# A change to a kernel

A Trainium2 kernel in Tile. Each change is traced through the code before it is run; then its result is given, and at the end why.

## The inputs

From the reference program:

~~~python
D_MODEL = 1024
BATCH = 1
SEQ = 512
DEPTH = 4
DEC_BATCH = 1
DEC_SEQ = 64
PAST_LEN = 256
CHUNK = 64
N_MIXERS = 3
N_A = (DEPTH + 2) // 3
N_B = (DEPTH + 1) // 3
N_C = DEPTH // 3
NORM_EPS = 1e-6
NEG_INF = -1e30
A_HEADS = 8
A_HEAD_DIM = D_MODEL // A_HEADS
A_WIDTH = A_HEADS * A_HEAD_DIM
A_BAND_CHUNKS = 9
A_REACH = (A_BAND_CHUNKS - 1) * CHUNK
A_REL_CLIP = 128
B_HEADS = 16
B_KV_HEADS = 4
B_HEAD_DIM = D_MODEL // B_HEADS
B_GROUP = B_HEADS // B_KV_HEADS
B_WIDTH = B_HEADS * B_HEAD_DIM
B_KV_WIDTH = B_KV_HEADS * B_HEAD_DIM
B_WINDOW = 128
B_BAND_CHUNKS = B_WINDOW // CHUNK + 1
B_REACH = B_WINDOW
C_HEADS = 16
C_NOPE = 64
C_ROPE = 32
C_QK = C_NOPE + C_ROPE
C_V = 64
C_Q_LORA = 512
C_KV_LORA = 256
C_WIDTH = C_HEADS * C_V
C_QBLOCK = 128
ROPE_THETA = 10000.0
kernel_name = 'hybrid_stream_encoder_step'
~~~

The reference program's inputs, by name, type and shape:

~~~text
x_prompt: float32 [1, 512, 1024]
x_sample: float32 [1, 64, 1024]
cache_a_k: float32 [2, 1, 256, 8, 128]
cache_a_v: float32 [2, 1, 256, 8, 128]
cache_b_k: float32 [1, 1, 128, 4, 64]
cache_b_v: float32 [1, 1, 128, 4, 64]
cache_c_kv: float32 [1, 1, 256, 256]
cache_c_kr: float32 [1, 1, 256, 32]
a_norm: float32 [2, 1024]
a_w_in: float32 [2, 1024, 4096]
a_q_norm: float32 [2, 128]
a_k_norm: float32 [2, 128]
a_rel_bias: float32 [2, 8, 257]
a_w_out: float32 [2, 1024, 1024]
b_norm: float32 [1, 1024]
b_w_in: float32 [1, 1024, 2560]
b_q_norm: float32 [1, 64]
b_k_norm: float32 [1, 64]
b_sinks: float32 [1, 16]
b_w_out: float32 [1, 1024, 1024]
c_norm: float32 [1, 1024]
c_w_in: float32 [1, 1024, 1824]
c_q_a_norm: float32 [1, 512]
c_w_qb: float32 [1, 512, 1536]
c_kv_a_norm: float32 [1, 256]
c_w_kvb: float32 [1, 256, 2048]
c_q_norm: float32 [1, 96]
c_k_norm: float32 [1, 96]
c_w_out: float32 [1, 1024, 1024]
~~~

## The kernel

This version passes the check below. Parts that the changes do not touch are left out, as marked.

~~~python
from contextlib import ExitStack
import numpy as np
import concourse.bass as bass
import concourse.tile as tile
from concourse import mybir
from concourse._compat import with_exitstack
F32 = mybir.dt.float32
F32R = mybir.dt.float32r
BF16 = mybir.dt.bfloat16
I32 = mybir.dt.int32
AF = mybir.ActivationFunctionType
ALU = mybir.AluOpType
AX = mybir.AxisListType.X
PSUM = bass.MemoryType.PSUM
D = 1024
KD = 8
SEQ = 512
DEC = 64
TOK = SEQ + DEC
PAST = 256
EPS = 1e-6
NEG = -1e30
TT = [(0, 128), (128, 128), (256, 128), (384, 128), (512, 64)]
HALF = TOK // 2
WT = 2 * TOK + DEC
MAGIC = float(0x5F3759DF)
@with_exitstack
def encoder_step(ctx: ExitStack, tc: tile.TileContext, I, O):
    nc = tc.nc
    V, S, G, PE = nc.vector, nc.scalar, nc.gpsimd, nc.tensor
    ld = nc.sync.dma_start
    const = ctx.enter_context(tc.tile_pool(name="const", bufs=1))
    big = ctx.enter_context(tc.tile_pool(name="big", bufs=2))
    wp = ctx.enter_context(tc.tile_pool(name="wp", bufs=9))
    work = ctx.enter_context(tc.tile_pool(name="work", bufs=2))
    tiny = ctx.enter_context(tc.tile_pool(name="tiny", bufs=6))
    ps = ctx.enter_context(tc.tile_pool(name="ps", bufs=2, space=PSUM))
    def sb(n, tag, bufs=None, dt=F32, pool=work):
        return pool.tile([128, n], dt, tag=tag, name=tag, bufs=bufs)
    def ps_mm():
        return ps.tile([128, 512], F32, tag="mm", name="mm", bufs=3)
    def ps_s():
        return ps.tile([128, 512], F32, tag="s", name="s", bufs=2)
    def ps_t():
        return ps.tile([128, 512], F32, tag="t", name="t", bufs=2)
    def ps_o():
        return ps.tile([128, 512], F32, tag="o", name="o", bufs=1)
    def v3(ap, n):
        return ap.rearrange("p (a b) -> p a b", b=n)
    def v4(ap, m, n):
        return ap.rearrange("p (a b c) -> p a b c", b=m, c=n)
    def bc(ap, *shape):
        return ap.to_broadcast(list(shape))
    ident = sb(128, "ident", pool=const)
# ... lines 55 to 60 left out
    def load_x(pool, src):
        x.clear()
        for t, (t0, tn) in enumerate(TT):
            xt = sb(D, f"x{t}", pool=pool)
            ld(xt[:tn], src[t0 : t0 + tn, :])
            x.append(xt)
    def col(src, n, tag, parts=128):
        c = sb(n, tag, pool=const)
        ld(c[:parts], src)
        return c
    def rstd(ss, tn, n, inv, eng=None):
        E = eng or V
        v = sb(n, "nv", pool=tiny)[:tn]
        y = sb(n, "ny", pool=tiny)[:tn]
        a = sb(n, "na", pool=tiny)[:tn]
        if isinstance(inv, list):
            for lo, hi, f in inv:
                E.tensor_scalar(out=v[:, lo:hi], in0=ss[:, lo:hi], scalar1=f, scalar2=EPS, op0=ALU.mult, op1=ALU.add)
        else:
            E.tensor_scalar(out=v, in0=ss, scalar1=inv, scalar2=EPS, op0=ALU.mult, op1=ALU.add)
        E.tensor_scalar(out=y.bitcast(I32), in0=v.bitcast(I32), scalar1=-0.5, scalar2=MAGIC, op0=ALU.mult, op1=ALU.add)
        for _ in range(3):
            E.tensor_tensor(out=a, in0=y, in1=y, op=ALU.mult)
            E.scalar_tensor_tensor(out=a, in0=a, scalar=-0.5, in1=v, op0=ALU.mult, op1=ALU.mult)
            E.scalar_tensor_tensor(out=y, in0=a, scalar=1.5, in1=y, op0=ALU.add, op1=ALU.mult)
        return y
    def split(h, l, src, eng=None):
        S.activation(h, src, AF.Copy)
        (eng or G).tensor_tensor(out=l, in0=src, in1=h.bitcast(F32), op=ALU.subtract)
    def load_w(srcs, n):
        w = sb(512, "ws", 3, pool=wp)
        c = 0
        for s in srcs:
            m = s.shape[-1]
            ld(w[:, c : c + m], s)
            c += m
        h = sb(512, "wh", dt=F32R, pool=wp)
        l = sb(512, "wl", dt=F32R, pool=wp)
        split(h[:, :n], l[:, :n], w[:, :n])
        return h, l
    def load_chunk(w, cols, kn=KD):
        n = sum(c[1] for c in cols)
        return [load_w([w[128 * k : 128 * k + 128, c0 : c0 + cn] for c0, cn in cols], n) for k in range(kn)]
    def lo_at(t0, nh):
        return nh if t0 == nh - DEC else nh + DEC + t0
    def mm_tok(xT, nh, t0, tn, pieces, n):
        p = ps_mm()
        last = len(pieces) - 1
        if tn == 128:
            out = p[:, :n]
            for i, (h, l) in enumerate(pieces):
                xh = xT[:, i, t0 : t0 + tn]
                xl = xT[:, i, nh + DEC + t0 : nh + DEC + t0 + tn]
                PE.matmul(out, xh, h[:, :n], start=(i == 0), stop=False)
                PE.matmul(out, xh, l[:, :n], start=False, stop=False)
                PE.matmul(out, xl, h[:, :n], start=False, stop=(i == last))
            return out
        out = p[:, :n]
        for i, (h, l) in enumerate(pieces):
            xs = xT[:, i, nh - DEC : nh + DEC]
            PE.matmul(out, xs, h[:, :n], start=(i == 0), stop=False)
            PE.matmul(out, xs, l[:, :n], start=False, stop=(i == last))
        lo = sb(512, "lo", 1)[:64, :n]
        S.activation(lo, out[64:128], AF.Copy)
        V.tensor_tensor(out=lo, in0=out[0:64], in1=lo, op=ALU.add)
        return lo
    def tr(out, in_, rows, perm=None):
        PE.transpose(out, in_, (perm or ident)[:rows, :rows])
    def hl_evac(dst_h, dst_l, src, gcol, n, tn):
        tmp = v3(sb(512, "hl", 2)[:, : n * 128], 128)[:, :, :tn]
        V.tensor_tensor(out=tmp, in0=src, in1=bc(gcol.unsqueeze(2), 128, n, tn), op=ALU.mult)
        split(dst_h, dst_l, tmp)
    def norm(t, gcol, xT):
        t0, tn = TT[t]
        ss = sb(1, "nss", pool=tiny)[:tn]
        junk = sb(D, "sq", 2, dt=BF16)[:tn]
        S.activation(junk, x[t][:tn], AF.Square, accum_out=ss)
        r = rstd(ss, tn, 1, 1.0 / D)
        for hf in range(2):
            xs = sb(512, "qs", 2)[:tn]
            V.tensor_scalar(out=xs, in0=x[t][:tn, hf * 512 : hf * 512 + 512], scalar1=r, scalar2=None, op0=ALU.mult)
            pt = v3(ps_t(), 128)
            for j in range(4):
                tr(pt[:, j, :tn], xs[:, j * 128 : j * 128 + 128], tn)
            k0 = hf * 4
            l0 = lo_at(t0, TOK)
            hl_evac(xT[:, k0 : k0 + 4, t0 : t0 + tn], xT[:, k0 : k0 + 4, l0 : l0 + tn], pt[:, :, :tn],
                    gcol[:, k0 : k0 + 4], 4, tn)
            if tn == DEC:
                V.tensor_copy(xT[:, k0 : k0 + 4, 2 * TOK : WT], xT[:, k0 : k0 + 4, TOK : TOK + DEC].bitcast(F32))
    def big_xT():
        return v3(big.tile([128, KD * WT], F32R, tag="T", name="T"), WT)
    def gates(xT, w, c0, ogs, done=None):
        pieces = load_chunk(w, [(c0, 128 * len(ogs))])
        for m, og in enumerate(ogs):
            for hf in range(2):
                cs = slice(hf * HALF, hf * HALF + HALF)
                ls = slice(TOK + DEC + cs.start, TOK + DEC + cs.stop)
                p = ps_mm()[:, :HALF]
                for k, (h, l) in enumerate(pieces):
                    wh = h[:, m * 128 : m * 128 + 128]
                    wl = l[:, m * 128 : m * 128 + 128]
                    PE.matmul(p, wh, xT[:, k, cs], start=(k == 0), stop=False)
                    PE.matmul(p, wh, xT[:, k, ls], start=False, stop=False)
                    PE.matmul(p, wl, xT[:, k, cs], start=False, stop=(k == KD - 1))
                th = sb(512, "sq", 2)[:, :HALF]
                S.activation(th, p, AF.Tanh, scale=0.5)
                g = th if done else og[:, cs]
                V.scalar_tensor_tensor(out=g, in0=th, scalar=1.0, in1=p, op0=ALU.add, op1=ALU.mult)
                if done:
                    G.tensor_tensor(out=og[:, cs], in0=og[:, cs], in1=g, op=ALU.mult)
            if done:
                done(m)
    def split_o(oT, b, src):
        S.activation(oT[:, b, :TOK], src, AF.Copy)
        for a, c in ((0, SEQ), (SEQ, TOK)):
            l0 = lo_at(a, TOK)
            G.tensor_tensor(out=oT[:, b, l0 : l0 + c - a], in0=src[:, a:c], in1=oT[:, b, a:c].bitcast(F32), op=ALU.subtract)
    def out_proj(w, oT, after):
        for nh in range(2):
            pieces = load_chunk(w, [(nh * 512, 512)])
            for t, (t0, tn) in enumerate(TT):
                p = mm_tok(oT, TOK, t0, tn, pieces, 512)
                xs = x[t][:tn, nh * 512 : nh * 512 + 512]
                V.tensor_tensor(out=xs, in0=p, in1=xs, op=ALU.add)
                after(t, nh)
    def o_evac(dst, o_ps, has_gate=False):
        if has_gate:
            V.scalar_tensor_tensor(out=dst, in0=o_ps, scalar=0.5, in1=dst, op0=ALU.mult, op1=ALU.mult)
        else:
            S.activation(dst, o_ps, AF.Copy, scale=0.5)
    def layer_a(li, xT):
        w = I["a_w_in"][li]
        with tc.tile_pool(name=f"la{li}", bufs=1, reuse_waits="tile") as lp:
# ... lines 195 to 199 left out
            def v_chunk(c):
                vt = v3(sb(5 * 512, "v", 1, pool=lp), 512)
                pieces = load_chunk(w, [(2048 + c * 512, 512)])
                for t, (t0, tn) in enumerate(TT):
                    p = mm_tok(xT, TOK, t0, tn, pieces, 512)
                    S.activation(vt[:tn, t, :], p, AF.Copy)
                    ld(O["av"][li, t0 : t0 + tn, c * 512 : c * 512 + 512], vt[:tn, t, :])
                return vt
            def qk_chunk(pr):
                pieces = load_chunk(w, [(pr * 256, 256), (1024 + pr * 256, 256)])
                qk = v3(sb(4 * TOK, "qk", 2, pool=lp), TOK)
                for t, (t0, tn) in enumerate(TT):
                    p = mm_tok(xT, TOK, t0, tn, pieces, 512)
                    sq = sb(512, "sq", 2)[:tn]
                    S.activation(sq, p, AF.Square)
                    ss = sb(4, "nss", pool=tiny)[:tn]
                    V.tensor_reduce(out=ss, in_=v3(sq, 128), axis=AX, op=ALU.add)
                    r = rstd(ss, tn, 4, 1.0 / 128)
                    qs = sb(512, "qs", 2)[:tn]
# ... lines 219 to 227 left out
            def softmax_tail(e, tot, rows):
                ri = sb(1, "ri", pool=tiny)[:rows]
                V.reciprocal(ri, tot)
                V.tensor_scalar(out=e, in0=e, scalar1=ri, scalar2=None, op0=ALU.mult)
            def attn_pair(pr, qk, vt):
# ... lines 233 to 235 left out
                R = I["a_rel"]
# ... lines 237 to 247 left out
                        sn = sb(512, "ex", 3)[:, :nk]
# ... lines 249 to 277 left out
                sn = sb(512, "ex", 3)[:, :320]
# ... lines 279 to 298 left out
                return tmps
            def gpair(pr, ogs):
                gates(xT, w, 3072 + 256 * pr, ogs, lambda m: split_o(oT, 2 * pr + m, ogs[m]))
            vt = v_chunk(0)
# ... lines 303 to 316 left out
    def layer_b(xT):
        w = I["b_w_in"][0]
        with tc.tile_pool(name="lb", bufs=1, reuse_waits="tile") as lp:
# ... lines 320 to 336 left out
            kT = v3(sb(4 * TOK, "kT", pool=lp), TOK)
# ... lines 338 to 346 left out
                sq = sb(512, "sq", 2)[:tn, :256]
                S.activation(sq, p[:, :256], AF.Square)
                S.activation(vt[:tn, t, :], p[:, 256:], AF.Copy)
                ss = sb(4, "nss", pool=tiny)[:tn]
                V.tensor_reduce(out=ss, in_=v3(sq, 64), axis=AX, op=ALU.add)
                r = rstd(ss, tn, 4, 1.0 / 64)
                qs = sb(512, "qs", 2)[:tn]
# ... lines 354 to 367 left out
                    sq = sb(512, "sq", 2)[:tn]
                    S.activation(sq, p, AF.Square)
                    ss = sb(8, "nss", pool=tiny)[:tn]
                    V.tensor_reduce(out=ss, in_=v3(sq, 64), axis=AX, op=ALU.add)
                    r = rstd(ss, tn, 8, 1.0 / 64)
                    qs = sb(512, "qs", 2)[:tn]
# ... lines 374 to 379 left out
            def sink_tail(nm, sums, sinks, n):
                d = sb(n, "sd", pool=tiny)
                V.tensor_tensor(out=d, in0=nm, in1=sinks, op=ALU.add)
                e4 = sb(n, "se", pool=tiny)
                S.activation(e4, d, AF.Exp)
                V.tensor_tensor(out=d, in0=e4, in1=sums, op=ALU.add)
                ri = sb(n, "ri", pool=tiny)
                V.reciprocal(ri, d)
                return ri
            def attn_group(g, qT):
                pb = 2 * (g % 2)
                bias = v3(sb(1024, "bb", 2, pool=lp), 256)
# ... lines 392 to 394 left out
                for t in range(4):
# ... lines 396 to 399 left out
                    exs = [v3(sb(512, "ex", 3), 256) for _ in range(2)]
# ... lines 401 to 421 left out
                    for c in range(nk // 128):
                        pt = v4(ps_t(), 2, 128)
                        for j in range(2):
                            for e in range(2):
                                tr(pt[:, e, j, :], exs[e][:, j, 128 * c : 128 * c + 128], 128)
                        pts = v4(sb(512, "pts", 2), 2, 128)
                        if c == 0:
                            S.activation(pts, pt, AF.Copy)
                        else:
                            V.tensor_copy(pts, pt)
                        ptl.append(pts)
                    for c, pts in enumerate(ptl):
                        for e in range(2):
                            PE.matmul(po[64 * e : 64 * e + 64, t % 2, :, :], vt[:, c0 + c, 64 * g : 64 * g + 64], pts[:, e, :, :],
                                      start=(c == 0), stop=(c == len(ptl) - 1))
                    if t % 2 == 1:
                        for j in range(2):
                            cs = slice(128 * (t - 1), 128 * (t + 1))
                            o_evac(v3(tmps[j][:, cs], 128), po[:, :, j, :])
                bs = v3(sb(384, "bs", 1, pool=lp), 192)
                ld(bs, I["bbias_s"][2 * g : 2 * g + 2].rearrange("j p c -> p j c"))
                s = v3(ps_s()[:, :384], 192)
                nm = sb(2, "nm", pool=tiny)
                sums = sb(2, "tot", pool=tiny)
                sn = v3(sb(512, "ex", 3)[:, :384], 192)
                ex = sn
                for j in range(2):
                    for e in range(2):
                        r = slice(64 * e, 64 * e + 64)
                        q = qT[r, pb + j, SEQ:TOK]
                        PE.matmul(s[r, j, 0:128], q, kc[r, g, :], start=True, stop=True)
                        PE.matmul(s[r, j, 128:192], q, kT[r, g, SEQ:TOK], start=True, stop=True)
                for j in range(2):
                    V.tensor_tensor_reduce(out=sn[:, j, :], in0=s[:, j, :], in1=bs[:, j, :], scale=-1.0,
                                           scalar=nsks[:, 2 * g + j : 2 * g + j + 1], op0=ALU.add, op1=ALU.min,
                                           accum_out=nm[:, j : j + 1])
                    S.activation(ex[:, j, :], sn[:, j, :], AF.Exp, bias=nm[:, j : j + 1], scale=-1.0, accum_out=sums[:, j : j + 1])
                ri = sink_tail(nm, sums, sks[:, 2 * g : 2 * g + 2], 2)
                for j in range(2):
                    V.tensor_scalar(out=ex[:, j, :], in0=ex[:, j, :], scalar1=ri[:, j : j + 1], scalar2=None, op0=ALU.mult)
                pt = v4(ps_t(), 2, 128)
                for j in range(2):
                    tr(pt[:, 0, j, :], ex[:, j, 0:128], 128)
                    tr(pt[:64, 1, j, :], ex[:, j, 128:192], 128)
                pts = v4(sb(512, "pts", 2), 2, 128)
                S.activation(pts[:, 0], pt[:, 0], AF.Copy)
                S.activation(pts[:64, 1], pt[:64, 1], AF.Copy)
                po = v3(ps_o()[:, :128], 64)
                for e in range(2):
                    r = slice(64 * e, 64 * e + 64)
                    PE.matmul(po[r], vc[:, 64 * g : 64 * g + 64], pts[:, 0, :, r], start=True, stop=False)
                for e in range(2):
                    r = slice(64 * e, 64 * e + 64)
                    PE.matmul(po[r], vt[:64, 4, 64 * g : 64 * g + 64], pts[:64, 1, :, r], start=False, stop=True)
                for j in range(2):
                    o_evac(tmps[j][:, SEQ:], po[:, j, :])
                return tmps
            def gpair(g, ogs):
                gates(xT, w, 1536 + 256 * g, ogs, lambda m: split_o(oT, 2 * g + m, ogs[m]))
            qT = q_chunk(0)
            og0 = attn_group(0, qT)
            qT1 = q_chunk(1)
            og1 = attn_group(1, qT)
            gpair(0, og0)
            og2 = attn_group(2, qT1)
            gpair(1, og1)
            og3 = attn_group(3, qT1)
            gpair(2, og2)
            gpair(3, og3)
        return oT
    def layer_c(xT):
        w = I["c_w_in"][0]
        with tc.tile_pool(name="lc", bufs=1, reuse_waits="tile") as lp:
            scale = 96 ** -0.5
            qag = col(I["c_q_a_norm"][0].rearrange("(k p) -> p k", p=128), 4, "qag")
            kvg = sb(256, "kvg", pool=lp)
            ld(kvg, I["c_kv_a_norm"].to_broadcast([128, 256]))
            qgc = sb(1, "cqg", pool=const)
            kgc = sb(1, "ckg", pool=const)
            for g, nm in ((qgc, "c_q_norm"), (kgc, "c_k_norm")):
                V.memset(g[:96], 1.0)
                ld(g[:64], I[nm][0, :64].rearrange("(p o) -> p o", o=1))
            V.tensor_scalar(out=qgc[:96], in0=qgc[:96], scalar1=scale, scalar2=None, op0=ALU.mult)
            cs = v3(sb(5 * 32, "cs", pool=lp), 32)
            sn_ = v3(sb(5 * 32, "sn_", pool=lp), 32)
            for tab, nm in ((cs, "rope_cos"), (sn_, "rope_sin")):
                ld(tab[:, 0:4], I[nm][:SEQ].rearrange("(t p) c -> p t c", p=128))
                ld(tab[:64, 4], I[nm][SEQ:])
            tabs = {}
            for nm in ("c_q_norm", "c_k_norm"):
                gb = sb(32, f"gb{nm}", pool=lp)
                ld(gb, I[nm][:, 64:96].to_broadcast([128, 32]))
                ta = v3(sb(5 * 32, f"ta{nm}", pool=lp), 32)
                tb = v3(sb(5 * 32, f"tb{nm}", pool=lp), 32)
                for (sl, rows) in ((slice(0, 4), 128), (slice(4, 5), 64)):
                    n = sl.stop - sl.start
                    V.tensor_tensor(out=ta[:rows, sl], in0=cs[:rows, sl], in1=bc(gb[:rows].unsqueeze(1), rows, n, 32), op=ALU.mult)
                    for a, b in ((0, 16), (16, 0)):
                        V.tensor_tensor(out=tb[:rows, sl, a : a + 16], in0=sn_[:rows, sl, a : a + 16],
                                        in1=bc(gb[:rows, b : b + 16].unsqueeze(1), rows, n, 16), op=ALU.mult)
                tabs[nm] = (ta, tb)
            def rope(out, y, tab, t, tn, n, E=G):
                ta, tb = tab
                t1 = v3(sb(128, "r1", 2)[:tn, : 32 * n], 32)
                t2 = v3(sb(128, "r2", 2)[:tn, : 32 * n], 32)
                E.tensor_tensor(out=t1, in0=y, in1=bc(ta[:tn, t].unsqueeze(1), tn, n, 32), op=ALU.mult)
                for a, b in ((0, 16), (16, 0)):
                    E.tensor_tensor(out=t2[:, :, a : a + 16], in0=y[:, :, b : b + 16],
                                    in1=bc(tb[:tn, t, a : a + 16].unsqueeze(1), tn, n, 16), op=ALU.mult)
                E.tensor_tensor(out=out, in0=t1, in1=t2, op=ALU.add)
            lat = big.tile([128, KD * WT], F32R, tag="T", name="T")
            cq = v3(lat[:, : 4 * 2 * TOK], 2 * TOK)
            NK = 832
            ckv = v3(lat[:, 8 * TOK : 8 * TOK + 4 * NK], 2 * NK)
            kr = v3(sb(7 * 32, "kr", pool=lp), 32)
            pieces = load_chunk(w, [(0, 512)])
            for t, (t0, tn) in enumerate(TT):
                p = mm_tok(xT, TOK, t0, tn, pieces, 512)
                ss = sb(1, "nss", pool=tiny)[:tn]
                junk = sb(512, "sq", 2)[:tn]
                S.activation(junk, p, AF.Square, accum_out=ss)
                r = rstd(ss, tn, 1, 1.0 / 512)
                c = sb(512, "qs", 2)[:tn]
                V.tensor_scalar(out=c, in0=p, scalar1=r, scalar2=None, op0=ALU.mult)
                pt = v3(ps_t(), 128)
                for j in range(4):
                    tr(pt[:, j, :tn], c[:, j * 128 : j * 128 + 128], tn)
                l0 = lo_at(t0, TOK)
                hl_evac(cq[:, :, t0 : t0 + tn], cq[:, :, l0 : l0 + tn], pt[:, :, :tn], qag, 4, tn)
            pieces = load_chunk(w, [(512, 288)])
            for t, (t0, tn) in enumerate(TT):
                p = mm_tok(xT, TOK, t0, tn, pieces, 288)
                ss = sb(2, "nss", pool=tiny)[:tn]
                junk = sb(512, "sq", 2)[:tn]
                S.activation(junk[:, :256], p[:, :256], AF.Square, accum_out=ss[:, 0:1])
                S.activation(junk[:, 256:288], p[:, 256:], AF.Square, accum_out=ss[:, 1:2])
                r = rstd(ss, tn, 2, [(0, 1, 1.0 / 256), (1, 2, 1.0 / 32)])
                c = sb(512, "qs", 2)[:tn, :256]
                V.scalar_tensor_tensor(out=c, in0=p[:, :256], scalar=r[:, 0:1], in1=kvg[:tn], op0=ALU.mult, op1=ALU.mult)
                y = sb(32, "y", 2)[:tn]
                V.tensor_scalar(out=y, in0=p[:, 256:], scalar1=r[:, 1:2], scalar2=None, op0=ALU.mult)
                kt = t if t < 4 else 6
                rope(kr[:tn, kt : kt + 1], y.unsqueeze(1), tabs["c_k_norm"], t, tn, 1)
                ld(O["ckv"][t0 : t0 + tn], c)
                ld(O["ckr"][t0 : t0 + tn], kr[:tn, kt])
                pt = v3(ps_t(), 128)
                for j in range(2):
                    tr(pt[:, j, :tn], c[:, j * 128 : j * 128 + 128], tn)
                k0 = 128 * kt
                l0 = lo_at(k0, NK)
                S.activation(ckv[:, :, k0 : k0 + tn], pt[:, 0:2, :tn], AF.Copy)
                V.tensor_tensor(out=ckv[:, :, l0 : l0 + tn], in0=pt[:, 0:2, :tn],
                                in1=ckv[:, :, k0 : k0 + tn].bitcast(F32), op=ALU.subtract)
            cst = v3(sb(512, "hl", 2), 256)
            ld(cst, I["cache_ckvT"].rearrange("(k p) t -> p k t", p=128))
            l0 = lo_at(SEQ, NK)
            split(ckv[:, :, 512:768], ckv[:, :, l0 : l0 + PAST], cst)
            ld(kr[:, 4:6], I["cache_c_kr"][0, 0].rearrange("(t p) c -> p t c", p=128))
            KT = [(128 * i, 128) for i in range(6)] + [(768, 64)]
            def q_group(g):
                pieces = load_chunk(I["c_w_qb"][0], [(384 * g, 384)], 4)
                qT = [v3(sb(2 * TOK, "q", 2, pool=lp), TOK) for _ in range(2)]
                for t, (t0, tn) in enumerate(TT):
                    p = mm_tok(cq, TOK, t0, tn, pieces, 384)
                    p3 = v3(p, 96)
                    sq = sb(512, "sq", 2)[:tn, :384]
                    S.activation(sq, p, AF.Square)
                    ss = sb(8, "nss", pool=tiny)[:tn]
                    V.tensor_reduce(out=ss[:, 0:4], in_=v3(sq, 96)[:, :, :64], axis=AX, op=ALU.add)
                    V.tensor_reduce(out=ss[:, 4:8], in_=v3(sq, 96)[:, :, 64:], axis=AX, op=ALU.add)
                    r = rstd(ss, tn, 8, [(0, 4, 1.0 / 64), (4, 8, 1.0 / 32)])
                    qs = v3(sb(512, "qs", 2)[:tn, :384], 96)
                    V.tensor_tensor(out=qs[:, :, :64], in0=p3[:, :, :64], in1=bc(r[:, 0:4].unsqueeze(2), tn, 4, 64), op=ALU.mult)
                    y = v3(sb(128, "y4", 2)[:tn], 32)
                    V.tensor_tensor(out=y, in0=p3[:, :, 64:], in1=bc(r[:, 4:8].unsqueeze(2), tn, 4, 32), op=ALU.mult)
                    rope(qs[:, :, 64:], y, tabs["c_q_norm"], t, tn, 4)
                    pt = v3(ps_t(), 128)
                    for j in range(4):
                        tr(pt[:96, j, :tn], qs[:, j, :], tn)
                    for j in range(2):
                        S.activation(qT[j][:96, :, t0 : t0 + tn], pt[:96, 2 * j : 2 * j + 2, :tn], AF.Copy, scale=qgc[:96])
                return qT
            def kv_group(g):
                pieces = load_chunk(I["c_w_kvb"][0], [(512 * g, 512)], 2)
                kT = [v3(sb(2 * NK, "k", 2, pool=lp), NK) for _ in range(2)]
                vt = [sb(7 * 128, "v", 2, pool=lp).rearrange("p (t c) -> p t c", c=128) for _ in range(2)]
                for t, (t0, tn) in enumerate(KT):
                    p = mm_tok(ckv, NK, t0, tn, pieces, 512)
                    p3 = v3(p, 128)
                    sq = sb(512, "sq", 2)[:tn, :256]
                    S.activation(v3(sq, 64), p3[:, :, :64], AF.Square)
                    ss = sb(4, "nss", pool=tiny)[:tn]
                    V.tensor_reduce(out=ss, in_=v3(sq, 64), axis=AX, op=ALU.add)
                    r = rstd(ss, tn, 4, 1.0 / 64)
                    qs = v3(sb(512, "qs", 2)[:tn, :384], 96)
                    V.tensor_tensor(out=qs[:, :, :64], in0=p3[:, :, :64], in1=bc(r.unsqueeze(2), tn, 4, 64), op=ALU.mult)
                    G.tensor_copy(qs[:, :, 64:], bc(kr[:tn, t].unsqueeze(1), tn, 4, 32))
                    for j in range(2):
                        S.activation(v3(vt[j][:tn, t, :], 64), p3[:, 2 * j : 2 * j + 2, 64:], AF.Copy)
                    pt = v3(ps_t(), 128)
                    for j in range(4):
                        tr(pt[:96, j, :tn], qs[:, j, :], tn)
                    for j in range(2):
                        V.tensor_scalar(out=kT[j][:96, :, t0 : t0 + tn], in0=pt[:96, 2 * j : 2 * j + 2, :tn], scalar1=kgc[:96],
                                        scalar2=None, op0=ALU.mult)
                return kT, vt
            cmask = sb(512, "cmask", pool=lp)
            G.memset(cmask, 0.0)
            G.memset(cmask[0:64, 448:512], NEG)
            def soft(s, n, mask):
                nm = sb(1, "nm", pool=tiny)
                ex = sb(512, "ex", 3)[:, :n]
                tot = sb(1, "tot", pool=tiny)
                if mask:
                    V.tensor_tensor_reduce(out=ex, in0=s, in1=cmask[:, 512 - n :], scale=-1.0, scalar=1e38,
                                           op0=ALU.add, op1=ALU.min, accum_out=nm)
                    S.activation(ex, ex, AF.Exp, bias=nm, scale=-1.0, accum_out=tot)
                else:
                    V.tensor_reduce(out=nm, in_=s, axis=AX, op=ALU.max, negate=True)
                    S.activation(ex, s, AF.Exp, bias=nm, accum_out=tot)
                ri = sb(1, "ri", pool=tiny)
                V.reciprocal(ri, tot)
                V.tensor_scalar(out=ex, in0=ex, scalar1=ri, scalar2=None, op0=ALU.mult)
                return ex
            def attn_pair(blk, qT, kT, vt):
                tmp, has = og[blk], blk < 4
                po = ps_o()
                for t in range(4):
                    nk = 128 * (t + 1)
                    ptl = []
                    for e in range(2):
                        s = ps_s()[:, :nk]
                        PE.matmul(s, qT[:96, e, 128 * t : 128 * t + 128], kT[:96, e, :nk], start=True, stop=True)
                        ex = soft(s, nk, True)
                        pt = ps_t()[:, :nk]
                        for c in range(t + 1):
                            tr(pt[:, 128 * c : 128 * c + 128], ex[:, 128 * c : 128 * c + 128], 128)
                        pts = sb(512, "pts", 2)[:, :nk]
                        S.activation(pts, pt, AF.Copy)
                        ptl.append(pts)
                    for c in range(t + 1):
                        for e in range(2):
                            PE.matmul(po[64 * e : 64 * e + 64, 128 * t : 128 * t + 128], vt[:, c, 64 * e : 64 * e + 64],
                                      ptl[e][:, 128 * c : 128 * c + 128], start=(c == 0), stop=(c == t))
                o_evac(tmp[:, :SEQ], po, has)
                s = ps_s()[:, :320]
                for e in range(2):
                    PE.matmul(s[64 * e : 64 * e + 64], qT[:96, e, SEQ:TOK], kT[:96, e, 512:832], start=True, stop=True)
                ex = soft(s, 320, False)
                pt = v3(ps_t(), 128)
                for c, cn in ((0, 128), (1, 128), (2, 64)):
                    tr(pt[:cn, c, :], ex[:, 128 * c : 128 * c + cn], 128)
                pts = v3(sb(512, "pts", 2), 128)
                S.activation(pts[:, 0:2, :], pt[:, 0:2, :], AF.Copy)
                S.activation(pts[:64, 2, :], pt[:64, 2, :], AF.Copy)
                po = ps_o()[:, :64]
                for c, cn in ((0, 128), (1, 128), (2, 64)):
                    for e in range(2):
                        r = slice(64 * e, 64 * e + 64)
                        PE.matmul(po[r], vt[:cn, 4 + c, r], pts[:cn, c, r], start=(c == 0), stop=(c == 2))
                o_evac(tmp[:, SEQ:], po, has)
            og = [sb(TOK, "og", 8, pool=lp) for _ in range(8)]
            def attend(g, qkv):
                qT, kT, vt = qkv
                for j in range(2):
                    attn_pair(2 * g + j, qT[j], kT[j], vt[j])
            def project(g):
                qT = q_group(g)
                return (qT,) + kv_group(g)
            def gpair(b0, done=None):
                gates(xT, w, 800 + 128 * b0, og[b0 : b0 + 2], done)
            qkv = project(0)
            gpair(0)
            attend(0, qkv)
            qkv = project(1)
            gpair(2)
            attend(1, qkv)
            qkv = project(2)
            attend(2, qkv)
            qkv = project(3)
            gpair(4, lambda m: None)
            attend(3, qkv)
            oT = big_xT()
            for b in range(6):
                split_o(oT, b, og[b])
            gpair(6, lambda m: split_o(oT, 6 + m, og[6 + m]))
        return oT
    gains = {}
    for nm, n in (("a", 2), ("b", 1), ("c", 1)):
        for i in range(n):
            gains[nm, i] = col(I[f"{nm}_norm"][i].rearrange("(k p) -> p k", p=128), KD, f"ng{nm}{i}")
    layers = [("a", 0), ("b", 0), ("c", 0), ("a", 1)]
    xT = big_xT()
    with tc.tile_pool(name="xp0", bufs=1) as xp:
# ... lines 716 to 718 left out
    dp = ctx.enter_context(tc.tile_pool(name="dp", bufs=1, space=bass.MemoryType.DRAM))
    x_src = I["x"]
    for i, (kind, li) in enumerate(layers):
        if kind == "a":
            oT = layer_a(li, xT)
        elif kind == "b":
            for la in range(2):
                ld(O["ak_c"][la], I["cache_a_k"][la, 0].rearrange("t h d -> t (h d)"))
                ld(O["av_c"][la], I["cache_a_v"][la, 0].rearrange("t h d -> t (h d)"))
            for nm in ("k", "v"):
                ld(O[f"b{nm}_c"], I[f"cache_b_{nm}"][0, 0, 64:].rearrange("t h d -> t (h d)"))
            oT = layer_b(xT)
        else:
            oT = layer_c(xT)
        x_new = dp.tile([TOK, D], F32, tag=f"xd{i}", name=f"xd{i}") if i < 3 else O["y"]
        nxt = {}
        def after(t, nh):
            t0, tn = TT[t]
            if i == 3:
                ld(x_new[t0 : t0 + tn, nh * 512 : nh * 512 + 512], x[t][:tn, nh * 512 : nh * 512 + 512])
            elif nh == 1:
                if t == 0:
                    nxt["xT"] = big_xT()
                ld(x_new[t0 : t0 + tn], x[t][:tn])
                norm(t, gains[layers[i + 1]], nxt["xT"])
        with tc.tile_pool(name=f"xp{i + 1}", bufs=1, reuse_waits="tile") as xp:
# ... lines 745 to 747 left out
        xT = nxt.get("xT")
_OUTS = {
# ... lines 750 to 757 left out
    "bv_c": (64, 256),
    "ckv": (TOK, 256),
    "ckr": (TOK, 32),
}
def _constants():
# ... lines 763 to 771 left out
    inv = (np.float32(10000.0) ** (-np.arange(half, dtype=np.float32) / np.float32(half))).astype(np.float32)
    pos = np.concatenate([np.arange(SEQ), PAST + np.arange(DEC)]).astype(np.float32)
    ang = pos[:, None] * inv[None, :]
    cos, sin = np.cos(ang).astype(np.float32), np.sin(ang).astype(np.float32)
# ... lines 776 to 780 left out
        "bbias_s": np.ascontiguousarray(samp),
        "rope_cos": np.concatenate([cos, cos], 1),
        "rope_sin": np.concatenate([-sin, sin], 1),
    }
def kernel(**inputs):
    import concourse.bacc as _bacc
    from concourse.bass_utils import run_bass_kernel_spmd as _run
    a = {k: np.asarray(v) for k, v in inputs.items()}
    arrays = _constants()
    arrays["x"] = np.concatenate([a["x_prompt"][0], a["x_sample"][0]], 0)
    for nm in ("a_w_in", "a_q_norm", "a_k_norm", "a_w_out", "b_w_in", "b_q_norm", "b_k_norm", "b_sinks", "b_w_out",
               "c_w_in", "c_q_a_norm", "c_w_qb", "c_kv_a_norm", "c_w_kvb", "c_q_norm", "c_k_norm", "c_w_out",
               "a_norm", "b_norm", "c_norm", "cache_a_k", "cache_a_v", "cache_b_k", "cache_b_v", "cache_c_kr"):
        arrays[nm] = a[nm]
    arrays["a_rel"] = a["a_rel_bias"][:, :, np.clip(639 - np.arange(640), 0, 256)]
    arrays["cache_akT"] = a["cache_a_k"][:, 0].transpose(0, 2, 3, 1)
    arrays["cache_bkT"] = a["cache_b_k"][0, 0].transpose(1, 2, 0)
    arrays["cache_ckvT"] = a["cache_c_kv"][0, 0].T
    arrays = {f"in_{k}": np.ascontiguousarray(v) for k, v in arrays.items()}
    nc = _bacc.Bacc("TRN2", target_bir_lowering=False, num_devices=1)
    ins = {k[3:]: nc.dram_tensor(k, v.shape, mybir.dt.from_np(v.dtype), kind="ExternalInput").ap() for k, v in arrays.items()}
    outs = {k: nc.dram_tensor(f"out_{k}", s, F32, kind="ExternalOutput").ap() for k, s in _OUTS.items()}
    with tile.TileContext(nc, schedule_with_timeline_sim=True) as tc:
        encoder_step(tc, ins, outs)
    res = _run(nc, [arrays], core_ids=[0]).results[0]
    r = {k: np.asarray(res[f"out_{k}"]) for k in _OUTS}
    akT = r["akT"].transpose(0, 3, 1, 2)
    av = r["av"].reshape(2, TOK, 8, 128)
    ak_c = r["ak_c"].reshape(2, PAST, 8, 128)
    av_c = r["av_c"].reshape(2, PAST, 8, 128)
    bk = r["bkT"].transpose(2, 0, 1)
    bv = r["bv"].reshape(192, 4, 64)
    out = (
# ... lines 814 to 818 left out
        bv[None, None, :128],
        r["ckv"][None, None, :SEQ],
        r["ckr"][None, None, :SEQ],
        np.concatenate([ak_c, akT[:, SEQ:]], 1)[:, None],
        np.concatenate([av_c, av[:, SEQ:]], 1)[:, None],
        np.concatenate([r["bk_c"].reshape(64, 4, 64), bk[128:]], 0)[None, None],
        np.concatenate([r["bv_c"].reshape(64, 4, 64), bv[128:]], 0)[None, None],
        r["ckv"][None, None, SEQ:],
        r["ckr"][None, None, SEQ:],
    )
    return tuple(np.ascontiguousarray(o) for o in out)
~~~

## The check

Each version is built for the chip and then run in the instruction-level simulator with its race detector on. The run must end, and the outputs must be finite and agree with the reference within bounds. A version can fail by a data race, a semaphore race, a deadlock, NaN or inf, wrong values, a read of memory that it has not written, or a refusal by the build. The simulator fills memory that was never written with NaN and refuses most reads of bytes that still belong to an earlier tile. Tile gives a tile its slot at its first write; tiles of one tag take their slots in the order in which the code first writes them, while other ready work may be reordered; a deadlock over slots is found when the kernel is built.

## Change 1, to the kernel above

~~~diff
--- before.py
+++ after.py
@@ -103,24 +103,25 @@
         return [load_w([w[128 * k : 128 * k + 128, c0 : c0 + cn] for c0, cn in cols], n) for k in range(kn)]
     def lo_at(t0, nh):
         return nh if t0 == nh - DEC else nh + DEC + t0
-    def mm_tok(xT, nh, t0, tn, pieces, n):
-        p = ps_mm()
+    def mm_tok(xT, nh, t0, tn, pieces, n, p=None, c0=0, w0=0):
+        p = p or ps_mm()
         last = len(pieces) - 1
-        if tn == 128:
-            out = p[:, :n]
-            for i, (h, l) in enumerate(pieces):
+        out = p[:, c0 : c0 + n]
+        ws = slice(w0, w0 + n)
+        for i, (h, l) in enumerate(pieces):
+            if tn == 128:
                 xh = xT[:, i, t0 : t0 + tn]
                 xl = xT[:, i, nh + DEC + t0 : nh + DEC + t0 + tn]
-                PE.matmul(out, xh, h[:, :n], start=(i == 0), stop=False)
-                PE.matmul(out, xh, l[:, :n], start=False, stop=False)
-                PE.matmul(out, xl, h[:, :n], start=False, stop=(i == last))
+                PE.matmul(out, xh, h[:, ws], start=(i == 0), stop=False)
+                PE.matmul(out, xh, l[:, ws], start=False, stop=False)
+                PE.matmul(out, xl, h[:, ws], start=False, stop=(i == last))
+            else:
+                xs = xT[:, i, nh - DEC : nh + DEC]
+                PE.matmul(out, xs, h[:, ws], start=(i == 0), stop=False)
+                PE.matmul(out, xs, l[:, ws], start=False, stop=(i == last))
+        if tn == 128:
             return out
-        out = p[:, :n]
-        for i, (h, l) in enumerate(pieces):
-            xs = xT[:, i, nh - DEC : nh + DEC]
-            PE.matmul(out, xs, h[:, :n], start=(i == 0), stop=False)
-            PE.matmul(out, xs, l[:, :n], start=False, stop=(i == last))
-        lo = sb(512, "lo", 1)[:64, :n]
+        lo = sb(512, "hl", 2)[:64, :n]
         S.activation(lo, out[64:128], AF.Copy)
         V.tensor_tensor(out=lo, in0=out[0:64], in1=lo, op=ALU.add)
         return lo
@@ -501,7 +502,7 @@
             for g, nm in ((qgc, "c_q_norm"), (kgc, "c_k_norm")):
                 V.memset(g[:96], 1.0)
                 ld(g[:64], I[nm][0, :64].rearrange("(p o) -> p o", o=1))
-            V.tensor_scalar(out=qgc[:96], in0=qgc[:96], scalar1=scale, scalar2=None, op0=ALU.mult)
+            V.scalar_tensor_tensor(out=qgc[:96], in0=qgc[:96], scalar=scale, in1=kgc[:96], op0=ALU.mult, op1=ALU.mult)
             cs = v3(sb(5 * 32, "cs", pool=lp), 32)
             sn_ = v3(sb(5 * 32, "sn_", pool=lp), 32)
             for tab, nm in ((cs, "rope_cos"), (sn_, "rope_sin")):
@@ -533,7 +534,8 @@
             cq = v3(lat[:, : 4 * 2 * TOK], 2 * TOK)
             NK = 832
             ckv = v3(lat[:, 8 * TOK : 8 * TOK + 4 * NK], 2 * NK)
-            kr = v3(sb(7 * 32, "kr", pool=lp), 32)
+            kslot = [v3(sb(2 * NK, f"k{j}", pool=lp), NK) for j in range(2)]
+            vslot = [v3(sb(7 * 128, f"v{j}", pool=lp), 128) for j in range(2)]
             pieces = load_chunk(w, [(0, 512)])
             for t, (t0, tn) in enumerate(TT):
                 p = mm_tok(xT, TOK, t0, tn, pieces, 512)
@@ -561,13 +563,16 @@
                 y = sb(32, "y", 2)[:tn]
                 V.tensor_scalar(out=y, in0=p[:, 256:], scalar1=r[:, 1:2], scalar2=None, op0=ALU.mult)
                 kt = t if t < 4 else 6
-                rope(kr[:tn, kt : kt + 1], y.unsqueeze(1), tabs["c_k_norm"], t, tn, 1)
+                kr = sb(32, "kr", 2)[:tn]
+                rope(kr.unsqueeze(1), y.unsqueeze(1), tabs["c_k_norm"], t, tn, 1)
                 ld(O["ckv"][t0 : t0 + tn], c)
-                ld(O["ckr"][t0 : t0 + tn], kr[:tn, kt])
+                ld(O["ckr"][t0 : t0 + tn], kr)
                 pt = v3(ps_t(), 128)
                 for j in range(2):
                     tr(pt[:, j, :tn], c[:, j * 128 : j * 128 + 128], tn)
+                tr(pt[:32, 2, :tn], kr, tn)
                 k0 = 128 * kt
+                V.tensor_copy(kslot[0][64:96, 0, k0 : k0 + tn], pt[:32, 2, :tn])
                 l0 = lo_at(k0, NK)
                 S.activation(ckv[:, :, k0 : k0 + tn], pt[:, 0:2, :tn], AF.Copy)
                 V.tensor_tensor(out=ckv[:, :, l0 : l0 + tn], in0=pt[:, 0:2, :tn],
@@ -576,11 +581,12 @@
             ld(cst, I["cache_ckvT"].rearrange("(k p) t -> p k t", p=128))
             l0 = lo_at(SEQ, NK)
             split(ckv[:, :, 512:768], ckv[:, :, l0 : l0 + PAST], cst)
-            ld(kr[:, 4:6], I["cache_c_kr"][0, 0].rearrange("(t p) c -> p t c", p=128))
-            KT = [(128 * i, 128) for i in range(6)] + [(768, 64)]
+            ld(kslot[0][64:96, 0, 512:768], I["cache_ckrT"])
+            for j, e in ((0, 1), (1, 0), (1, 1)):
+                V.tensor_copy(kslot[j][64:96, e, :], kslot[0][64:96, 0, :])
             def q_group(g):
                 pieces = load_chunk(I["c_w_qb"][0], [(384 * g, 384)], 4)
-                qT = [v3(sb(2 * TOK, "q", 2, pool=lp), TOK) for _ in range(2)]
+                qT = [v3(sb(2 * TOK, "q", 3, pool=lp), TOK) for _ in range(2)]
                 for t, (t0, tn) in enumerate(TT):
                     p = mm_tok(cq, TOK, t0, tn, pieces, 384)
                     p3 = v3(p, 96)
@@ -601,29 +607,29 @@
                     for j in range(2):
                         S.activation(qT[j][:96, :, t0 : t0 + tn], pt[:96, 2 * j : 2 * j + 2, :tn], AF.Copy, scale=qgc[:96])
                 return qT
-            def kv_group(g):
-                pieces = load_chunk(I["c_w_kvb"][0], [(512 * g, 512)], 2)
-                kT = [v3(sb(2 * NK, "k", 2, pool=lp), NK) for _ in range(2)]
-                vt = [sb(7 * 128, "v", 2, pool=lp).rearrange("p (t c) -> p t c", c=128) for _ in range(2)]
-                for t, (t0, tn) in enumerate(KT):
-                    p = mm_tok(ckv, NK, t0, tn, pieces, 512)
-                    p3 = v3(p, 128)
-                    sq = sb(512, "sq", 2)[:tn, :256]
-                    S.activation(v3(sq, 64), p3[:, :, :64], AF.Square)
-                    ss = sb(4, "nss", pool=tiny)[:tn]
+            def kv_pair(pr, pieces):
+                kT, vt = kslot[pr % 2], vslot[pr % 2]
+                for ts, tn in (((0, 1), 128), ((2, 3), 128), ((4, 5), 128), ((6,), 64)):
+                    n = len(ts)
+                    p = ps_mm()
+                    for i, t in enumerate(ts):
+                        r_ = mm_tok(ckv, NK, 128 * t, tn, pieces, 256, p, 256 * i, 256 * (pr % 2))
+                    p = (p if n == 2 else r_)[:, : 256 * n]
+                    p4 = v4(p, 2, 128)
+                    sq = sb(512, "sq", 2)[:tn, : 128 * n]
+                    S.activation(v4(sq, 2, 64), p4[:, :, :, :64], AF.Square)
+                    S.activation(v4(vt[:tn, ts[0] : ts[0] + n, :].rearrange("p t c -> p (t c)"), 2, 64), p4[:, :, :, 64:], AF.Copy)
+                    ss = sb(4, "nss", pool=tiny)[:tn, : 2 * n]
                     V.tensor_reduce(out=ss, in_=v3(sq, 64), axis=AX, op=ALU.add)
-                    r = rstd(ss, tn, 4, 1.0 / 64)
-                    qs = v3(sb(512, "qs", 2)[:tn, :384], 96)
-                    V.tensor_tensor(out=qs[:, :, :64], in0=p3[:, :, :64], in1=bc(r.unsqueeze(2), tn, 4, 64), op=ALU.mult)
-                    G.tensor_copy(qs[:, :, 64:], bc(kr[:tn, t].unsqueeze(1), tn, 4, 32))
-                    for j in range(2):
-                        S.activation(v3(vt[j][:tn, t, :], 64), p3[:, 2 * j : 2 * j + 2, 64:], AF.Copy)
-                    pt = v3(ps_t(), 128)
-                    for j in range(4):
-                        tr(pt[:96, j, :tn], qs[:, j, :], tn)
-                    for j in range(2):
-                        V.tensor_scalar(out=kT[j][:96, :, t0 : t0 + tn], in0=pt[:96, 2 * j : 2 * j + 2, :tn], scalar1=kgc[:96],
-                                        scalar2=None, op0=ALU.mult)
+                    r = rstd(ss, tn, 2 * n, 1.0 / 64)
+                    qs = sb(512, "qs", 2)[:tn, : 128 * n]
+                    V.tensor_tensor(out=v3(qs, 64), in0=v3(p, 128)[:, :, :64], in1=bc(r.unsqueeze(2), tn, 2 * n, 64), op=ALU.mult)
+                    pt = ps_t()[:, : n * tn]
+                    for i in range(n):
+                        tr(pt[:, 128 * i : 128 * i + tn], qs[:, 128 * i : 128 * i + 128], tn)
+                    k0 = 128 * ts[0]
+                    V.tensor_copy(kT[:64, 0, k0 : k0 + n * tn], pt[:64])
+                    S.activation(kT[:64, 1, k0 : k0 + n * tn], pt[64:], AF.Copy)
                 return kT, vt
             cmask = sb(512, "cmask", pool=lp)
             G.memset(cmask, 0.0)
@@ -681,26 +687,29 @@
                         PE.matmul(po[r], vt[:cn, 4 + c, r], pts[:cn, c, r], start=(c == 0), stop=(c == 2))
                 o_evac(tmp[:, SEQ:], po, has)
             og = [sb(TOK, "og", 8, pool=lp) for _ in range(8)]
-            def attend(g, qkv):
-                qT, kT, vt = qkv
-                for j in range(2):
-                    attn_pair(2 * g + j, qT[j], kT[j], vt[j])
-            def project(g):
-                qT = q_group(g)
-                return (qT,) + kv_group(g)
             def gpair(b0, done=None):
                 gates(xT, w, 800 + 128 * b0, og[b0 : b0 + 2], done)
-            qkv = project(0)
+            qT, kv = {}, {}
+            def q_proj(g):
+                qT[2 * g], qT[2 * g + 1] = q_group(g)
+            def kv_proj(p):
+                if p % 2 == 0:
+                    kv["w"] = load_chunk(I["c_w_kvb"][0], [(256 * p, 512)], 2)
+                kv[p] = kv_pair(p, kv["w"])
+            q_proj(0)
+            kv_proj(0)
+            kv_proj(1)
             gpair(0)
-            attend(0, qkv)
-            qkv = project(1)
-            gpair(2)
-            attend(1, qkv)
-            qkv = project(2)
-            attend(2, qkv)
-            qkv = project(3)
-            gpair(4, lambda m: None)
-            attend(3, qkv)
+            for p in range(8):
+                attn_pair(p, qT.pop(p), *kv.pop(p))
+                if p % 2 == 0 and p < 6:
+                    q_proj(p // 2 + 1)
+                if p < 6:
+                    kv_proj(p + 2)
+                if p == 1:
+                    gpair(2)
+                if p == 6:
+                    gpair(4, lambda m: None)
             oT = big_xT()
             for b in range(6):
                 split_o(oT, b, og[b])
@@ -790,11 +799,12 @@
     arrays["x"] = np.concatenate([a["x_prompt"][0], a["x_sample"][0]], 0)
     for nm in ("a_w_in", "a_q_norm", "a_k_norm", "a_w_out", "b_w_in", "b_q_norm", "b_k_norm", "b_sinks", "b_w_out",
                "c_w_in", "c_q_a_norm", "c_w_qb", "c_kv_a_norm", "c_w_kvb", "c_q_norm", "c_k_norm", "c_w_out",
-               "a_norm", "b_norm", "c_norm", "cache_a_k", "cache_a_v", "cache_b_k", "cache_b_v", "cache_c_kr"):
+               "a_norm", "b_norm", "c_norm", "cache_a_k", "cache_a_v", "cache_b_k", "cache_b_v"):
         arrays[nm] = a[nm]
     arrays["a_rel"] = a["a_rel_bias"][:, :, np.clip(639 - np.arange(640), 0, 256)]
     arrays["cache_akT"] = a["cache_a_k"][:, 0].transpose(0, 2, 3, 1)
     arrays["cache_bkT"] = a["cache_b_k"][0, 0].transpose(1, 2, 0)
+    arrays["cache_ckrT"] = a["cache_c_kr"][0, 0].T
     arrays["cache_ckvT"] = a["cache_c_kv"][0, 0].T
     arrays = {f"in_{k}": np.ascontiguousarray(v) for k, v in arrays.items()}
     nc = _bacc.Bacc("TRN2", target_bir_lowering=False, num_devices=1)
~~~

### Trace

1. The hunks in order.
   - `mm_tok`: gains `p, c0, w0`, so it can write columns `c0:c0+n` of a given PSUM tile using weight columns `w0:w0+n`. `lo` moves from tag "lo" (1) to "hl" (2).
   - `qgc`: now also multiplied by `kgc`.
   - `kslot`/`vslot`: four tiles "k0", "k1", "v0", "v1" in `lp`. `kr` becomes a rotating work tile.
   - Latent loop: transposes `kr` into `pt[:32, 2]` and copies it to `kslot[0][64:96, 0]`.
   - Cache: a DMA of `cache_ckrT`, then three copies to the other rope rows.
   - Tag "q": 2 to 3 buffers.
   - `kv_group` becomes `kv_pair`: one head pair, two token tiles per bank.
   - Driver loop: goes over eight pairs.
   - Host: `cache_c_kr` is replaced by `cache_ckrT`.

2. `mm_tok` with defaults: `c0=0`, `w0=0` give `out = p[:, :n]` and `h[:, 0:n]`, the old operands. The call order of matmuls is the same. `p = p or ps_mm()` relies on a tile object being true. Nothing printed shows otherwise, and the Trainium skill does not say.

3. Do two accumulation groups in one bank hurt each other? For `ts=(0,1)`, i=0 runs two pieces × three matmuls on columns 0:256 and ends. Then i=1 starts on 256:512 with `start=True`. The Trainium skill's PSUM page says such a start clears the bank's bits, not its data, and harms only a group still open. Group 0 has issued its last matmul, and matmuls complete in program order. Both halves keep their sums, 256+256 = 512 fp32, one bank. Closed.

4. Weight columns. `load_chunk(..., [(256 * p, 512)], 2)` runs at even p, so p=2 loads columns 512:1024, pairs 2 and 3. Pair 3 uses `w0 = 256`. Two heads of 64+64 make 256 columns per pair. This matches the old `512 * g`.

5. Token tiles. Tile 5: `t0=640`, low part at 832+64+640 = 1536, ending at 1664 = 2·NK. Tile 6 has `t0=768`, `tn=64`, and `xs` is 768:896, high then low. `lo_at(768, 832)` is 832, so the low part was written there. `r_` is `lo` [64, 256], selected by `p if n == 2 else r_`. Shapes agree.

6. `kv_pair` layouts. n=2: `p4` is [128, 2, 2, 128] and `sq` is viewed as [128, 2, 2, 64]. The `vt` slice of two 128-column rows merges to 256 and becomes [128, 2, 2, 64], giving `vt[:, t, 64e:64e+64]` as attention reads. `ss` has four columns, and `rstd` is called with 4. n=1: 2 columns, `sq` 128. `qs` holds 128 columns per token tile, head 0 then head 1, so each transpose puts head 0 on partitions 0–63 and head 1 on 64–127.

7. Evacuation: `kT[:64, 0, k0:k0+256]` takes `pt[:64]`, and `kT[:64, 1, ...]` takes `pt[64:]` through ScalarE, moving from partition 64 to 0. `S.activation(lo, out[64:128], AF.Copy)` makes that same move. Each operand covers 64 partitions from an aligned start, and both are fp32. For tile 6, `n * tn = 64`, filling 768:832. The two engines reading one bank are ordered by Tile's bank tracking.

8. Who writes rows 64:96 before `kT[:96, e, :nk]` is read? In the latent loop kt = 0..3 fills 0:512 and kt = 6 fills 768:832. The DMA of [32, 256] fills 512:768. `V.tensor_copy(kslot[j][64:96, e, :], kslot[0][64:96, 0, :])` reads all 832 columns afterwards in code. (0,1), (1,0), (1,1) cover the rest. `kv_pair` writes only `[:64]`, so these rows survive every reuse. Closed against an unwritten read.

9. The transpose `tr(pt[:32, 2, :tn], kr, tn)` has input [tn, 32], identity [tn, tn], output [32, tn]. The copy goes from PSUM 0–31 to SBUF 64–95, 32 partitions at a quadrant start. `kr` is written by GpSimd in SBUF, which never touches PSUM here.

10. Gains. Old score: (q·gq·scale)·(k·gk) on rows 0–63. New: (q·gq·scale·gk)·k, the same product. `kgc[64:96]` stays 1.0 from the memset, and `kr` already carries its gain through `tabs["c_k_norm"]`. Both column loads precede the fused multiply in code. Values agree up to rounding.

11. Slot reuse across the loop. Pairs 0 and 1 fill slots 0 and 1. p=0 attends from slot 0, then `kv_proj(2)` rewrites slot 0. p=1 attends from slot 1, then `kv_proj(3)` rewrites it. Middle p=4: attend, `q_proj(3)`, `kv_proj(6)` with new weights. p=5 projects 7. p=6 and p=7 project nothing. Every write follows the old readers in trace order, so Tile adds the write-after-read waits.

12. Can tag "q" lock with three slots? `q_proj(1)` comes after `attn_pair(0)`, while pair 1 is live: 1 + 2 = 3. At p=2 pair 3 is live, plus 4 and 5: 3 again. At p=4 likewise. The waited slot is freed by instructions earlier in code. No cycle.

13. Weight slots: two pieces survive from even p to the next `kv_proj`, with no other load between. `q_proj` needs 4 and `gpair` needs 8 of the 9, after the second use. Tag "hl": `lo` is consumed before `hl_evac` makes its tile, and `cst` is read by `split` straight away. In the last `kv_pair` trip `lo` has its readers before anything waits on it.

14. Gate order. `gpair(0)` and `gpair(2)` write og 0–3 before pairs 0–3 attend, with `has` true. `gpair(4)` after p=6 multiplies og 4 and 5, filled at p=4 and 5. `gpair(6)` runs last. `oT` takes the `lat` slot after the last `mm_tok` on `ckv`, at p=5. Closed.

15. Space in layer c, bytes per partition:
    - `lp`: 1024+640+640+256+2560+13312+7168+13824+2048+18432 = 59904.
    - `big`: 77824. `wp`: 43008.
    - `work`, printed tags: 4096+4096+4096+6144+4096+2048+256+1024+256 = 26112.
    - `tiny`: nine tags × 6 × 32 = 1728.
    - `const`, printed: 512 + about 224.

    The sum is about 209312 against 212992 (208 KiB, which the Trainium skill gives as approximate), leaving 3680. The change itself adds 4608+256−2048−896 = 1920. Constants in the omitted lines are not counted, so this is close but shows no overflow.

16. Omitted `layer_a`, `attn_group` and host lines call `mm_tok` only through printed forms where visible. The printed `q_group` reads its result before another "hl" tile is made.

17. Weighing: no certain fault was met. The riskiest new access is the read of `kslot` rows 64:96 across all pairs, closed by the three full-width `V.tensor_copy` lines and by `kv_pair` writing only `[:64]`. The remaining doubt is the SBUF margin and the truth test on `p`. The forecast is a pass.

Verdict before the run: it passes the check (chance of passing: 84 in 100).

### Result

The version passed the check.

## Why change 1 passed

A near version deadlocked:

~~~text
DeadlockException: Deadlock detected!
Tile T_11987 (needed by I-11988, InstActivation from kernel.py::176) is waiting for a slot of tag 'T' (without tag= or offset=, a tile's tag is its name) of pool 'big' (bufs=2); all of that tag's slots are held by T_6741, T_7084.
Tile wh_9179 (needed by I-9181, InstActivation from kernel.py::88) is waiting for a slot of tag 'wh' (without tag= or offset=, a tile's tag is its name) of pool 'wp' (bufs=9); all of that tag's slots are held by wh_8975, wh_8981, wh_9137, wh_9143, wh_9149, wh_9155, wh_9161, wh_9167, wh_9173.
[cut]
~~~

From that version to this one:

~~~diff
--- before.py
+++ after.py
@@ -707,5 +707,5 @@
                 if p < 6:
                     kv_proj(p + 2)
-                if p == 0:
+                if p == 1:
                     gpair(2)
                 if p == 6:
~~~

The deciding place is the rotation of tag "wh" in pool `wp`, which has nine buffers. `kv_proj` loads two pieces at even pairs and keeps them in `kv["w"]` for the odd pair's `kv_pair`. `gpair(2)` loads eight, because `load_chunk` defaults to `kn=KD`.

With `if p == 1:`, the code reaches `gpair(2)` after `kv_proj(3)`, the last reader of the two kept pieces. Their slots can then be released, and eight fit in nine.

The near version had `if p == 0:`. There `gpair(2)` followed `kv_proj(2)` while `kv_proj(3)` was still to come: 2 + 8 = 10 pieces. The message shows this count. wh_9179 waits while nine are held: wh_8975 and wh_8981, likely the kept pair, and seven from wh_9137 to wh_9173, likely the first seven gate pieces.

The kept pair is freed only by work written later, which likely sits behind the unfinished gate work. The wait on T_11987 for tag 'T' is likely downstream, since `oT` is made after all of this.

The rule comes from the message and the code: tiles of one tag that are live together, counted in code order, must fit its `bufs`, unless the reads that would free a slot can be reordered ahead of the write that waits for it.

On a chip. No chip run of this version is shown, and a pass in the simulator leaves that open.

The trace in hindsight. Step 13 decided it: two pieces survive only to the next `kv_proj`, and `gpair` needs 8 of 9 "after the second use". That is the margin the near version broke with 2 + 8 = 10. The byte sums of step 15 recount to 59904 for `lp`, 209312 in all and 3680 left. Step 17 ranked the `kslot` rows as the riskiest access and did not name the `wp` margin, though step 13 had closed it. The result settles two doubts for this build and simulator: the SBUF margin and the truth test in `p = p or ps_mm()`. Step 15 left out unprinted constants, and step 16 rested on omitted `layer_a`, `attn_group` and host lines.

To carry over. When a change keeps loaded weight tiles alive across later calls, count at each call placed between the load and the last reader the kept tiles plus that call's own tiles of the same tag, against the tag's `bufs`. Here 2 + 8 exceeds 9 at `p == 0`; at `p == 1` the kept two have had their last reader, and 8 fit.
